# A change to a kernel

A Trainium2 kernel in raw Bass. Each change is traced through the code before it is run; then its result is given, and at the end why.

## The inputs

From the reference program:

~~~python
D_MODEL = 1024
BATCH = 1
SEQ = 1024
DEPTH = 2
HEAD_DIM = 64
N_MIXERS = 2
A_Q_HEADS = 16
A_KV_HEADS = 4
A_HALF_WINDOW = 128
B_GROUPS = ((128, 1), (512, 4), (2048, 16))
B_Q_HEADS = 8
B_KV_HEADS = 2
D_FF = -(-8 * D_MODEL // (3 * 256)) * 256
A_QKV = (A_Q_HEADS + 2 * A_KV_HEADS) * HEAD_DIM
B_QKV = len(B_GROUPS) * (B_Q_HEADS + 2 * B_KV_HEADS) * HEAD_DIM
A_OUT = A_Q_HEADS * HEAD_DIM
B_OUT = B_Q_HEADS * HEAD_DIM
N_A_LAYERS = (DEPTH + 1) // 2
N_B_LAYERS = DEPTH // 2
RMS_EPS = 1e-6
NEG = -1e30
DEPTH_2 = 1
MIX_WIDTH = D_MODEL
SSM_WIDTH = MIX_WIDTH // 2
CONV_WIDTH = MIX_WIDTH - SSM_WIDTH
SSM_GROUP = 16
SSM_N_GROUPS = SSM_WIDTH // SSM_GROUP
SSM_STATE = 64
CONV_HEAD_DIM = 64
CONV_N_HEADS = CONV_WIDTH // CONV_HEAD_DIM
CONV_K = 3
DT_MIN = 0.001
DT_MAX = 0.1
EPS = 1e-6
IN_COLS = 2 * SSM_WIDTH + 4 * CONV_WIDTH
_drawn_inputs = setup_inputs
def setup_inputs(seed=0):
    out = dict(first_inputs(seed))
    for name, value in second_inputs(seed + 1).items():
        if name != "x":
            out[name + "_2"] = value
    return out
def setup_inputs(seed=0):
    import zlib
    import numpy as np
    out = dict(_drawn_inputs(seed))
    spreads = {}
    factors = {'norm_mix': 4.277,
     'a_sink': 62.376,
     'norm_gain_2': 3.372,
     'ssm_a_re_2': 64.0,
     'ssm_a_im_2': 49.672,
     'ssm_log_dt_2': 51.712,
     'ssm_b_re_2': 64.0,
     'ssm_b_im_2': 64.0,
     'ssm_c_re_2': 64.0,
     'ssm_c_im_2': 64.0,
     'ssm_d_2': 3.426,
     'b_glu_2': 200.0,
     'final_norm_gain_2': 23.882}
    for name, (base, spread) in spreads.items():
        noise = np.random.default_rng([zlib.crc32(name.encode()), seed]).standard_normal(out[name].shape)
        drawn = base * np.exp(spread * noise) if base else spread * noise
        out[name] = jnp.asarray(drawn.astype(out[name].dtype))
    for name, factor in factors.items():
        out[name] = (out[name] * factor).astype(out[name].dtype)
    return out
~~~

## The kernel

This version passes the check below. Parts that the changes do not touch are left out, as marked.

~~~python
from contextlib import ExitStack
import concourse.bass as bass
import numpy as np
from concourse import mybir
F32 = mybir.dt.float32
F32R = mybir.dt.float32r
ALU = mybir.AluOpType
ACT = mybir.ActivationFunctionType
P = 128
D = 1024
S = 1024
KC = D // P
ST = S // P
HALF = 512
# ... lines 15 to 28 left out
class Unit:
    def __init__(self, layer, head, group, dil, chunks, first, pad, slope):
        self.layer, self.head, self.group, self.dil = layer, head, group, dil
        self.chunks = chunks
        self.first = first
# ... lines 34 to 109 left out
    use = Ledger()
# ... lines 111 to 197 left out
def two_blocks_kernel(nc, x, x_rows, c, ada_tiles, columns, ffn_w_in, ffn_w_out, a_tiles, a_w_out, a_sink,
# ... lines 199 to 203 left out
    with ctx:
        def sb(name, shape, dt=F32):
            return ctx.enter_context(nc.sbuf_tensor(name, shape, dt))
        def sem(name):
            return ctx.enter_context(nc.semaphore(name))
        with ExitStack() as parts:
            def part(name, shape):
                return parts.enter_context(nc.sbuf_tensor(name, shape, F32R))
# ... lines 212 to 240 left out
        psum = ctx.enter_context(nc.psum_tensor("psum", [P, 4096], F32))
        acc = [psum[:, 1024 * d:1024 * d + 1024] for d in range(4)]
# ... lines 243 to 251 left out
        for layer, (n_out, width, keys, vals) in enumerate(((8, 384, S, 8), (12, 256, S + P, 9))):
            o_, q_, k_, vt_, v_, s_, p_, b_, d_, e_ = places(
                n_out * S, 4 * S, 2 * keys, keys, 2 * vals * DH, 8 * width, 8 * width, 8 * width, width, 0 if layer == 0 else P)
# ... lines 255 to 308 left out
        bank = {"a": psum[:, 3072:3584], "b": psum[:, 3584:4096], "c": psum[:, 2048:2560], "e": psum[:, 2560:3072]}
# ... lines 310 to 395 left out
        scores_ready = sem("scores_ready")
        scores_read = sem("scores_read")
# ... lines 398 to 453 left out
        lag_used = sem("lag_used")
        gained_last = sem("gained_last")
        x_spilled = [sem(f"x_spilled{k}") for k in range(KC)]
        h2_ready = sem("h2_ready")
        var5_ready = sem("var5_ready")
        var_ready = sem("var_ready")
        tile_high = sem("tile_high")
        tile_split = sem("tile_split")
        u_step = sem("u_step")
        y_high_ready = sem("y_high_ready")
        y_split = sem("y_split")
        turned_high = sem("turned_high")
        turned_split = sem("turned_split")
        stored = sem("stored")
        block = ctx.enter_context(nc.Block())
        win_rows = [ffn_w_in[l].rearrange("(k p) n -> p k n", p=P) for l in range(2)]
        wout_rows = [ffn_w_out[l].rearrange("(f p) n -> p f n", p=P) for l in range(2)]
        wo_rows = [a_w_out[0].rearrange("(k p) n -> p k n", p=P), b_w_out[0].rearrange("(k p) n -> p k n", p=P)]
        x_columns = x_rows.rearrange("(k p) t -> p k t", p=P)
        in2_rows = w_in_2[0].rearrange("(k p) n -> p k n", p=P)
        glu_rows = w_glu_2[0].rearrange("(k p) n -> p k n", p=P)
        out2_rows = w_out_2[0].rearrange("(k p) n -> p k n", p=P)
        def acc_number(name):
            return ACC[name][:2]
        def product_number(f, s, name):
            return 7 * s + (147 * f + PRODUCTS.index(name) - 6)
        def operand_number(f, s, turn, name):
            return 7 * s + (151 * f + turn.index(name) - 2)
        def first_number(f, name):
            return 151 * f + FIRST_TURN.index(name) + 1
        def combined_number(f, s, name):
            return 4 * s + (84 * f + COMBINED.index(name) - 3)
        def kept_number(f, s, name):
            return 4 * s + (84 * f + KEPT.index(name) - 3)
        def added_number(f, s, name):
            return 4 * s + (84 * f + ADDED.index(name) - 3)
        def read_by(last):
            if last[0] == "downs":
                return down_done, KC * STEPS * (last[1] + 1)
            if last[0] == "product":
                return product_done, product_number(last[1], STEPS - 1, last[2])
            if last[0] in ("kv", "q0", "q1"):
                return proj_ready[1], bank_use(1, last[0] + "1", last[1]) + 1
            if last[0] == "u step":
                return u_step, last[1] + 1
            d, number = acc_number(last)
            return acc_ready[d], number
        def tile_parts(name):
            s = WTS[name][0]
            return wpair[s][:, 0:1024], w_low[s][:, 1024:2048], w_low[s][:, 0:1024]
        def first_place(what, half):
            at = S * ("kv", "q0", "q1").index(what) + HALF * half
            return psum[:, at:at + HALF]
        def squared(n, k):
            return last_squares[k] if n == 6 else hT[:, k, :]
        def split_at(t, last):
            u, n = t // 8, t % 8
            if u + 1 < last and n in (1, 4):
                return ("q0" if n == 1 else "q1"), u + 1
            if u + 2 < last and n == 7:
                return "kv", u + 2
            if u + 1 == last and n in (1, 2, 3) and n < (3 if u < 4 else 4):
                return "wo", int(u >= 4), n - 1
            return None
        def alone(t):
            return t // 8 in (3, 9)
        def s_place(t):
            lay = LAY[UNITS[t // 8].layer]
            if not alone(t):
                return lay["s"][:, t % 2]
# ... lines 524 to 531 stand in the diff
        def as_f32(ap):
            return ap.bitcast(F32)
        def half_of(ap, half, dil):
            return in_sequence(ap, dil)[:, :, HALF * half // dil:HALF * (half + 1) // dil]
        def by_dilation(ap, dil):
            return ap.rearrange("p (a r) -> p r a", r=dil)
        def in_sequence(ap, dil):
            return ap.rearrange("p (r a) -> p r a", r=dil)
        @block.sync
        def _(sp):
            def into(name):
                s, last, _ = WTS[name]
                if last:
                    done, number = read_by(last)
                    sp.wait_ge(done, number)
                return wpair[s], w_landed[s]
            def load(name, rows, k):
                w, landed = into(name)
                sp.dma_start(w[:, :].rearrange("p (k n) -> p k n", k=k), rows).then_inc(landed, 16)
            def load_tile(name, rows, k):
                w, landed = into(name)
                sp.dma_start(w[:, 0:1024].rearrange("p (k n) -> p k n", k=k), rows).then_inc(landed, 16)
            def load_mix(what, u):
                w, landed = into((what, u))
                tiles, first = (a_tiles, 0) if u < 4 else (b_tiles, 4)
                sp.dma_start(w[:, 0:1024], tiles[3 * (u - first) + ("kv", "q0", "q1").index(what)]).then_inc(landed, 16)
            def load_steps(f, following):
                lasts, _ = WTS[("ffn", f)]
                def part(name, s, ahead=0):
                    row, col = RAW.index(name) % 2, RAW.index(name) // 2
                    sp.dma_start(part_raw[name].rearrange("p (k n) -> p k n", k=4),
                                 win_rows[f][:, 4 * row:4 * row + 4, bass.ds(P * s + (FF * col + P * ahead), P)]).then_inc(part_landed[name], 16)
                def down(h, s):
                    sp.dma_start(down_raw[h].rearrange("p (f n) -> p f n", f=1),
                                 wout_rows[f][:, bass.ds(s, 1), HALF * h:HALF * h + HALF]).then_inc(down_landed[h], 16)
                def step(s, first=False, last=None):
                    if not last:
                        if not first:
                            sp.wait_ge(combined, combined_number(f, s, "S1"))
                            part("A21", s + 1)
                    if not first:
                        sp.wait_ge(down_done, 8 * s + (176 * f - 8))
                        down(1, s - 1)
                    if not last:
                        sp.wait_ge(product_done, product_number(f, s, "P1"))
                        part("A11", s, ahead=1)
                        sp.wait_ge(product_done, product_number(f, s, "P2"))
                        part("A12", s + 1)
                        if first:
                            sp.wait_ge(combined, combined_number(f, s, "S1"))
                            part("A21", s + 1)
                        sp.wait_ge(part_split, operand_number(f, s, OPERANDS, "A22"))
                        part("A22", s + 1)
                    if last:
                        last(0)
                    sp.wait_ge(down_done, 8 * s + (176 * f - 4))
                    down(0, s)
                    if last:
                        last(1)
                done, number = read_by(lasts[1])
                sp.wait_ge(done, number)
                for name in FIRST_TURN:
                    part(name, 0)
                done, number = read_by(lasts[0])
                sp.wait_ge(done, number)
                for h in range(2):
                    down(h, 0)
                for name in ("A21", "A22"):
                    sp.wait_ge(part_split, first_number(f, name))
                    part(name, 1)
# ... lines 602 to 695 left out
        def _(pool):
# ... lines 697 to 723 left out
            def bias_tables(u):
                a = UNITS[u]
                lay = LAY[a.layer]
                w = P * a.chunks
                src = lay["dist16"] if a.dil == 16 else lay["dist"]
                if u % 4 >= 2 or u >= 6:
                    pool.wait_ge(scores_read, 32 * (u - 1))
# ... lines 731 to 869 left out
            for j in range(TB):
                cmul(cpow[:, 0, :, j + 1, :], cpow[:, 1, :, j + 1, :], cpow[:, 0, :, j, :], cpow[:, 1, :, j, :], turns(a_r, GC), turns(a_i, GC), minus=True)
            nc.gpsimd.memset(phase[:, 0, :, 0:1], 1.0)
            after(nc.gpsimd.memset(phase[:, 1, :, 0:1], 0.0))
            for k in range(7):
                n = 2 ** k
                tr, ti = turn_r[:, 16 * k:16 * k + 16], turn_i[:, 16 * k:16 * k + 16]
                for at in range(0, n, 32):
                    m = min(32, n - at)
                    cmul(phase[:, 0, :, n + at:n + at + m], phase[:, 1, :, n + at:n + at + m],
                         phase[:, 0, :, at:at + m], phase[:, 1, :, at:at + m], turns(tr, m), turns(ti, m))
            nc.gpsimd.memset(lag_, 0.0).then_inc(powers_ready, 1)
            pool.wait_ge(powers_ready, 1)
            for half in range(2):
                pool.wait_ge(lag_ready, half + 1)
                for i in range(TB):
                    pool.dma_start(lag[GC * i:GC * i + GC, NP * half:NP * half + NP, GC * i:P],
                                   by_lag[half].rearrange("p g j h -> p g (j h)")[:, :, 0:P - GC * i]).then_inc(lag_landed, 16)
        @block.tensor
        def _(pe):
            def take(name):
                d, number, freed = ACC[name]
                if freed:
                    pe.wait_ge(acc_free[d], freed)
                return acc[d], acc_ready[d]
            def weights(name):
                s, _, landed = WTS[name]
                pe.wait_ge(w_landed[s], landed)
                return wpair[s]
            def dense(dst, chunks, w, src, first=True, last=True):
                for n, k in enumerate(chunks):
                    for t in range(2):
                        mm = nc.tensor.matmul(dst[:, HALF * t:HALF * t + HALF], w(k), src(k)[:, HALF * t:HALF * t + HALF],
                                              start=first and n == 0, stop=last and n == len(chunks) - 1)
                return mm
            def split_products(dst, chunks, high, low, src_high, src_low, wait=None, first=True, last=True, halves=range(2)):
                for n, k in enumerate(chunks):
                    if wait:
                        wait(k)
                    for w, srcs in ((high, (src_high, src_low)), (low, (src_high,))):
                        for m, src in enumerate(srcs):
                            for t in halves:
                                mm = nc.tensor.matmul(dst[:, HALF * t:HALF * t + HALF], w(k), src(k)[:, HALF * t:HALF * t + HALF],
                                                      start=first and n == 0 and w is high and m == 0,
                                                      stop=last and n == len(chunks) - 1 and w is low)
                return mm
            def spare_products(n, dst=psum[:, 3584:3840]):
                for _ in range(n):
                    nc.tensor.matmul(dst, ident[:, :], pick[:, 0:2, :], start=True, stop=True)
            def norm(n):
                dst, ready = take(("norm sum", n))
                spare_products(3 if n in (1, 3) else 8, psum[:, 0:256] if n == 2 else psum[:, 3584:3840])
                for t in range(ST):
                    if n in (1, 3) and t == 0:
                        pe.wait_ge(half_summed, 1 + n // 2)
                    if t == (ST // 2 if n in (1, 3) else 0):
                        pe.wait_ge(squares_summed, (KC - 1) * (norm_turn(n) + 1))
                    mm = nc.tensor.matmul(dst[:, t:t + 1], squared(n, 0)[:, P * t:P * t + P], ones[:, :], start=True, stop=True)
                mm.then_inc(ready, 1)
                if n == 6:
                    return
                dst, ready = take(("norm spread", n))
                spare_products(3)
                pe.wait_ge(rstd_ready, n + 1)
                for t in range(ST):
                    mm = nc.tensor.matmul(dst[:, P * t:P * t + P], rst[:, n, 4, t:t + 1].to_broadcast([P, P]), ident[:, :], start=True, stop=True)
                mm.then_inc(ready, 1)
                spare_products(8)
            def tile_of(name, k):
# ... lines 939 to 946 stand in the diff
                    if k == 0:
                        pe.wait_ge(proj_free[half], bank_use(half, use, u))
                    project_chunk(u, what, half, k, psum[:, HALF * half:HALF * half + HALF])
            def project_chunk(u, what, half, k, dst):
                high, low = tile_of((what, u), KC)
                rows = slice(HALF * half, HALF * half + HALF)
                nc.tensor.matmul(dst, high[:, k, :], hT_high[:, k, rows], start=k == 0, stop=False)
                nc.tensor.matmul(dst, high[:, k, :], h_low_mix[:, k, rows], start=False, stop=False)
                mm = nc.tensor.matmul(dst, low[:, k, :], hT_high[:, k, rows], start=False, stop=k == KC - 1)
                if k == KC - 1:
                    mm.then_inc(proj_ready[half], 1)
            def project_first(u):
                for k in range(KC):
                    if u == 0:
                        for n in range(k + 2 if k else 0, min(k + 3, KC)):
                            turn_x(n)
                    pe.wait_ge(h_ready, KC * 2 * UNITS[u].layer + k + 1)
                    for what in ("kv", "q0"):
                        for half in range(2):
                            project_chunk(u, what, half, k, first_place(what, half))
                for k in range(KC):
                    if k == 6:
                        turn_values(u)
                    for half in range(2):
                        project_chunk(u, "q1", half, k, first_place("q1", half))
            def turn_x(k):
                dst, ready = take(("xn", k))
                pe.wait_ge(scaled_ready, ST)
                for t in range(ST):
                    mm = nc.tensor.matmul(dst[:, P * t:P * t + P], x_start[:, t, P * k:P * k + P], scaled_ident[:, t, :], start=True, stop=True)
                mm.then_inc(ready, 1)
            def turn_values(u):
                lay = LAY[UNITS[u].layer]
                pe.wait_ge(proj_free[0], bank_use(0, "v", u))
                pe.wait_ge(proj_free[1], bank_use(1, "kv1", u) + (2 if u in (0, 4) else 1))
                if u == 4:
                    pe.wait_ge(pad_ready, 2)
                for n in range(UNITS[u].vtiles):
                    at = DH * n if n < ST else 3072
                    mm = nc.tensor.transpose(psum[:, at:at + DH], lay["vT"][0:DH, P * n:P * n + P], ident[0:DH, 0:DH])
                mm.then_inc(proj_ready[0], 1)
            def scores(t, pair):
                u, n = t // 8, t % 8
                a, lay = UNITS[u], LAY[UNITS[u].layer]
                if n == 0:
                    for half in range(2):
                        pe.wait_ge(proj_free[half], bank_use(half, f"q{pair}{half}", u) + 1)
                    pe.wait_ge(k_ready, 4 * (u + 1))
                lo, hi = a.window(n)
# ... lines 996 to 1003 stand in the diff
                    rows = slice(DH * (h % 2), DH * (h % 2) + DH)
                    nc.tensor.matmul(score_place(t, h)[:, lo:hi], lay["q"][rows, u % 2, h // 2, P * n:P * n + P],
                                     lay["k"][rows, u % 2, key + lo:key + hi], start=True, stop=True).then_inc(scores_ready, 1)
            def turn(t):
                u, n = t // 8, t % 8
                lay = LAY[UNITS[u].layer]
                pe.wait_ge(p_ready, t + 1)
                if t:
                    pe.wait_ge(pt_read, t)
                for m, (c, _) in enumerate(UNITS[u].parts(n)):
                    for h in range(4):
                        mm = nc.tensor.transpose(psum[:, 2048 + HALF * m + P * h:2048 + HALF * m + P * h + P],
                                                 s_place(t)[:, h, P * c:P * c + P], ident[:, :])
                mm.then_inc(pt_ready, 1)
            def outputs(t):
                u, n = t // 8, t % 8
                lay = LAY[UNITS[u].layer]
                parts = UNITS[u].parts(n)
                if n == 0:
                    pe.wait_ge(proj_free[0], bank_use(0, "v", u) + 1)
                pe.wait_ge(pt_read, t + 1)
                if t:
                    pe.wait_ge(o_read, t)
                for m, (_, vt) in enumerate(parts):
                    pt = lay["pt"][:, t % 2, HALF * m:HALF * m + HALF].rearrange("p (m r q) -> p r m q", m=2, r=2)
                    for r in range(2):
                        mm = nc.tensor.matmul(psum[DH * r:DH * r + DH, 3584:3840], lay["v"][:, u % 2, vt, :], pt[:, r],
                                              start=m == 0, stop=m == len(parts) - 1)
                mm.then_inc(o_ready, 1)
            def attention(first, last):
                if first:
                    _, freed = ACC[("mix", UNITS[first].layer)]
                    for d in range(2):
# ... lines 1037 to 1048 stand in the diff
                    if t + 1 < 8 * last:
                        scores(t + 1, 0)
                        scores(t + 1, 1)
                    if 8 * last - 8 <= t <= 8 * last:
                        turn(t - 1)
                    if first == 0 and t == 33:
                        first_output(range(2))
                    if t >= 8 * last - 8:
                        outputs(t - 2)
            def first_output(chunks):
                dst, ready = take(("wo", 0, 0)) if 0 in chunks else (acc[0], acc_ready[0])
                high, low = tile_of(("wo", 0, 0), KC)
                mm = split_products(dst, chunks, lambda k: high[:, k, :], lambda k: low[:, k, :], lambda k: o_high[0][k], lambda k: o_low[0][k],
                                    lambda k: pe.wait_ge(o_split, k + 1), 0 in chunks, KC - 1 in chunks)
                if KC - 1 in chunks:
                    mm.then_inc(ready, 1)
            def feed(l, f):
                _, freed = ACC[("ffn", l)]
                def by_chunk(ap):
                    return ap.rearrange("p (k n) -> p k n", k=4)
                def first_step():
                    for d in range(4):
                        if freed[d]:
                            pe.wait_ge(acc_free[d], freed[d])
                    for k in range(KC):
                        pe.wait_ge(h_ready, KC * (2 * l + 1) + k + 1)
                        names = ("A11", "A21") if k < 4 else ("A12", "A22")
                        pe.wait_ge(part_split, first_number(f, names[1]))
                        for dst, name in zip(acc, names):
                            high, low = by_chunk(part_high[name]), by_chunk(part_low[name])
                            mm = split_products(dst, [k], lambda k: high[:, k % 4, :], lambda k: low[:, k % 4, :], lambda k: hT_high[:, k, :],
                                                lambda k: h_low[:, k, :], None, k == 0, k == KC - 1)
                        if k % 4 == 3:
                            mm.then_inc(first_done, 1)
                def product(s, name, operand, dst, high_of, low_of, start=True):
                    pe.wait_ge(part_split, operand_number(f, s, OPERANDS, operand))
                    high, low = by_chunk(part_high[operand]), by_chunk(part_low[operand])
                    for k in range(4):
                        nc.tensor.matmul(bank[dst], high[:, k, :], high_of(k), start=start and k == 0, stop=False, skip_group_check=not start)
                        nc.tensor.matmul(bank[dst], high[:, k, :], low_of(k), start=False, stop=False, skip_group_check=not start)
                        mm = nc.tensor.matmul(bank[dst], low[:, k, :], high_of(k), start=False, stop=k == 3, skip_group_check=not start)
                    mm.then_inc(product_done, 1)
                def with_h(s, name, operand, dst, first, half):
                    rows = slice(HALF * half, HALF * half + HALF)
                    product(s, name, operand, dst, lambda k: hT_high[:, first + k, rows], lambda k: h_low[:, first + k, rows])
                def with_token(s, name, operand, dst, token, start=True):
                    product(s, name, operand, dst, lambda k: token_high[token][:, k, :], lambda k: token_low[token][:, k, :], start)
                def down(s, b, ms, first=False, places=(0, 1) * 4):
                    for m in ms:
                        h, before = m // 4, [n for n in range(m) if places[n] == places[m]]
                        if m == 0:
                            pe.wait_ge(hid_high_made, s + (STEPS * f + 1))
                        if m % 4 == 0:
                            pe.wait_ge(down_split, 2 * s + (2 * STEPS * f + 1 + h))
                        if before:
                            pe.wait_ge(down_added, 8 * s + (176 * f + before[-1] + 1))
                        elif not first and places[m] < 2:
                            pe.wait_ge(down_added, 8 * s + (176 * f + places[m] - 1))
                        cols = slice(P * (m % 4), P * (m % 4) + P)
                        dst, high, low = acc[places[m]], down_high[h][:, cols], down_low[h][:, cols]
                        for n, (w, src) in enumerate(((high, hid_high_at[b]), (low, hid_high_at[b]), (high, hid_low_at[b]))):
                            if m == 0 and n == 2:
                                pe.wait_ge(hid_parts, s + (STEPS * f + 1))
                            for t in range(2):
                                mm = nc.tensor.matmul(dst[:, HALF * t:HALF * t + HALF], w, src[:, t, :], start=n == 0, stop=n == 2)
                        mm.then_inc(down_done, 1)
                def step(s, b, first=False, last=False):
                    if not first:
                        pe.wait_ge(product_added, added_number(f, s - 1, "X1"))
                    with_h(s, "P1", "A11", "a", 0, 0)
# ... lines 1119 to 1156 left out
            def project_o(layer, m, chunks, tile, at):
                dst, ready = take(("wo", layer, m))
                high, low = tile_of(tile, chunks)
                wait = (lambda k: pe.wait_ge(o_split, KC * layer + k + 1)) if m == 0 else None
                for halves in ((range(2),) if m < KC - 1 else ((0,), (1,))):
                    split_products(dst, range(chunks), lambda k: high[:, k, at:at + P], lambda k: low[:, k, at:at + P],
                                   lambda k: o_high[layer][k], lambda k: o_low[layer][k], wait, halves=halves).then_inc(ready, 1)
# ... lines 1164 to 1171 left out
            for g, dil in enumerate((1, 4, 16)):
                dst, ready = take(("lse", g))
                for n in range(ST):
                    rows = arena[:, 12288 + 64 * g + 8 * n:12288 + 64 * g + 8 * n + 32]
                    for q in range(4):
                        if dil == 1:
                            if q != n // 2:
                                continue
                            cols, at = ident[:, :], P * (n % 2)
                        elif dil == 4:
                            if q // 2 != n % 2:
                                continue
# ... lines 1184 to 1190 left out
            def alpha(m, g):
                turn, place = 3 * m + g, alpha_place(m, g)
                if m == 0:
                    pe.wait_ge(share_split, g + 1)
                if turn > 1:
                    pe.wait_ge(alpha_read, turn - 1)
                for n, q in enumerate((0, 2, 1, 3)):
                    if n > 1:
                        pe.wait_ge(pick_step, 4 * turn + n - 1)
# ... lines 1200 to 1278 left out
            def z_with_lags(e):
                dst, ready = take(("z", e))
                high, low = tile_of(("z", e), KC)
                for k in range(KC):
                    mm = split_products(dst, [k], lambda k: high[:, k, :], lambda k: low[:, k, :], lambda k: hT_high[:, k, :],
                                        lambda k: h_low_mix[:, k, :], None, k == 0, k == KC - 1)
                    for n in (8 * e + k,) if e == 0 else (8 + 2 * k, 9 + 2 * k) if k < 4 else ():
                        if n % 4 == 0:
                            take(("lag", n // 4))
                        for r in range(2):
                            pair = lag_pair(n // 4, n % 4, r)
                        if n % 4 == 3:
                            pair.then_inc(acc_ready[2 + n // 4 % 2], 1)
# ... lines 1292 to 1434 left out
        def _(act):
# ... lines 1436 to 1578 left out
            def queries(u, m, half):
                a = UNITS[u]
                act.wait_ge(proj_ready[half], bank_use(half, f"q{m}{half}", u) + 1)
                src = psum[:, HALF * half:HALF * half + HALF] if u not in (0, 4) else first_place(f"q{m}", half)
                nc.scalar.activation(half_of(LAY[a.layer]["q"][:, u % 2, m, :], half, a.dil), by_dilation(src, a.dil), ACT.Copy,
                                     scale=1 / 8).then_inc(proj_free[half], 1)
            def exponentials(t):
                u, n = t // 8, t % 8
                a, lay = UNITS[u], LAY[UNITS[u].layer]
                ti = t if a.layer == 0 else t - 32
                lo, hi = a.window(n)
                if a.layer == 0:
# ... lines 1591 to 1597 left out
            def turned_copy(t):
# ... lines 1599 to 1603 left out
                nc.scalar.activation(LAY[UNITS[u].layer]["pt"][:, t % 2, 0:cols], psum[:, 2048:2048 + cols], ACT.Copy).then_inc(pt_read, 1)
# ... lines 1605 to 1631 left out
            def o_highs(layer, k):
                nc.scalar.activation(o_high[layer][k], LAY[layer]["oT"][:, k, :], ACT.Copy).then_inc(o_high_ready, 1)
# ... lines 1634 to 1783 left out
        def _(dve):
# ... lines 1785 to 1898 left out
            def feed(l, f):
# ... lines 1900 to 1904 left out
                def combine(s, name, first=False):
# ... lines 1906 to 1914 left out
                    elif name == "S1":
# ... lines 1916 to 2017 left out
                combine(1, "S3", first=True)
                low(1, "A11")
                token(0, "T3", "T2", "T3", slice(0, 4))
                token(1, "T2", "T2", "T1", slice(0, 2))
                for t in range(2):
                    dve.wait_ge(gate_ready, 2 * STEPS * f + t + 1)
                    dve.wait_ge(first_done, 2 * f + 2)
                    nc.vector.tensor_tensor(hid_raw[0][:, t, :], gate_half[:, t, :], acc[1][:, HALF * t:HALF * t + HALF], ALU.mult).then_inc(hid_made, 1)
                combine(1, "S2", first=True)
                combine(1, "S4", first=True)
                low(1, "A12")
                down_lows(0, 0)
                hidden_low(0, 0)
                token_lows(1, "T3")
                low(1, "S3")
                token(2, "T2", "T2", "T1", slice(2, 4))
                second_step()
                with dve.Fori(0, (STEPS - 4) // 2) as i:
                    for b in range(2):
                        step(2 * i + (2 + b), b)
                step(STEPS - 2, 0)
                if l == 1:
                    first, second = (vec[:, GAINS + 8 * n:GAINS + 8 * n + 8] for n in (4, 5))
                    nc.vector.tensor_tensor(gain[:, 4, :], first, first, ALU.mult)
                    nc.vector.tensor_tensor(gain[:, 5, :], first, second, ALU.mult).then_inc(gg_ready, 1)
                    dve.wait_ge(gg_ready, KC + 1)
                step(STEPS - 1, 2, last=True)
                tile_lows(("conv", 0, 0) if l else ("kv", 4))
                for m in range(KC):
                    add_down(STEPS - 1, m, acc[LAST_PLACES[m]])
                    if m == 0:
                        down_lows(STEPS - 1, 1)
                    if l == 0:
                        sum_squares(2, m - 1)
                    if l == 1 and m == 1:
                        tile_lows(("conv", 0, 1))
                    if l == 1 and m >= 5:
                        gained_low(m - 5)
            def keys_values(u, half):
                a, lay = UNITS[u], LAY[UNITS[u].layer]
                dve.wait_ge(proj_ready[half], bank_use(half, f"kv{half}", u) + 1)
                src = psum[:, HALF * half:HALF * half + HALF]
                for row in (0, DH):
                    dst = lay["k"][row:row + DH, u % 2, a.pad:a.pad + S]
                    nc.vector.tensor_copy(half_of(dst, half, a.dil), by_dilation(src[0:DH], a.dil)).then_inc(k_ready, 1)
                dst = lay["vT"][0:DH, a.pad:a.pad + S]
                nc.vector.tensor_copy(half_of(dst, half, a.dil), by_dilation(src[DH:P], a.dil)).then_inc(proj_free[half], 1)
            def values(u):
                a = UNITS[u]
                v = LAY[a.layer]["v"][:, u % 2]
                dve.wait_ge(proj_ready[0], bank_use(0, "v", u) + 1)
                if a.vtiles > ST:
                    nc.vector.tensor_copy(v[:, ST, :], psum[:, 3072:3072 + DH])
                nc.vector.tensor_copy(v[:, 0:ST, :].rearrange("p n d -> p (n d)"), psum[:, 0:HALF]).then_inc(proj_free[0], 1)
            def biased(t, pair):
                u, n = t // 8, t % 8
                a, lay = UNITS[u], LAY[UNITS[u].layer]
                ti = t if a.layer == 0 else t - 32
                lo, hi = a.window(n)
                if pair == 0:
                    if n == 0:
                        dve.wait_ge(bias_ready, 4 * (u + 1))
                    if t >= 2:
                        dve.wait_ge(pt_ready, t - 2 if alone(t) else t - 1)
                    if a.layer == 1 and a.chunks == 2:
                        if lo > 0:
                            nc.vector.memset(lay["s"][:, t % 2, :, 0:lo], 0.0)
                        if hi < P * a.chunks:
                            nc.vector.memset(lay["s"][:, t % 2, :, hi:P * a.chunks], 0.0)
                for h in (2 * pair, 2 * pair + 1):
                    e = 4 * t + h
                    start = sink[:, 4 * a.head + h:4 * a.head + h + 1] if a.layer == 0 else LOWEST
                    dve.wait_ge(scores_ready, e + 1)
                    nc.vector.tensor_tensor_reduce(out=s_place(t)[:, h, lo:hi], in0=score_place(t, h)[:, lo:hi], in1=lay["bias"][:, u % 2, h, lo:hi],
                                                   scale=1.0, scalar=start, op0=ALU.add, op1=ALU.max,
                                                   accum_out=stat_m[:, ti, h:h + 1]).then_inc(scores_read, 1)
                if pair == 0:
                    return
                dve.wait_ge(scores_read, 4 * t + 4)
                nc.vector.tensor_scalar(stat_n[:, ti, :], stat_m[:, ti, :], -1.0, None, ALU.mult).then_inc(max_ready, 1)
                if a.layer == 0:
                    dve.wait_ge(max_ready, t + 1)
                    nc.vector.tensor_tensor(stat_s[:, t, 0, :], sink[:, 4 * a.head:4 * a.head + 4], stat_n[:, t, :], ALU.add).then_inc(sink_ready, 1)
            def normalised(t):
                u, n = t // 8, t % 8
                a, lay = UNITS[u], LAY[UNITS[u].layer]
                ti = t if a.layer == 0 else t - 32
                lo, hi = a.window(n)
                dve.wait_ge(exp_ready, t + 1)
                total = stat_l[:, ti, :]
                if a.layer == 0:
                    total = stat_s[:, t, 2, :]
                    after(nc.vector.tensor_tensor(total, stat_l[:, t, :], stat_s[:, t, 1, :], ALU.add))
                after(nc.vector.reciprocal(stat_i[:, ti, :], total))
                for h in range(4):
                    s = s_place(t)[:, h, lo:hi]
                    ins = nc.vector.tensor_scalar(s, s, stat_i[:, ti, h:h + 1], None, ALU.mult)
                ins.then_inc(p_ready, 1)
            def outputs(t):
                u, n = t // 8, t % 8
                a, lay = UNITS[u], LAY[UNITS[u].layer]
                m = 4 * a.group + 2 * a.head if a.layer == 1 else 2 * a.head
                dve.wait_ge(o_ready, t + 1)
                dst, rows = lay["oT"][:, m:m + 2, :], psum[:, 3584:3840].rearrange("p (m q) -> p m q", m=2)
                if a.dil == 1:
                    dst = dst[:, :, P * n:P * n + P]
                elif a.dil == 4:
                    dst = dst.rearrange("p m (a r) -> p m r a", r=4)[:, :, n // 2, P * (n % 2):P * (n % 2) + P]
                else:
                    dst = dst.rearrange("p m (a r) -> p m r a", r=16)[:, :, 2 * n:2 * n + 2, :]
                    rows = rows.rearrange("p m (r a) -> p m r a", r=2)
                nc.vector.tensor_copy(dst, rows).then_inc(o_read, 1)
            def attention(first, last):
                tile_lows(("q1", first))
                keys_values(first, 0)
                keys_values(first, 1)
                values(first)
                tile_lows(("kv", first + 1))
                for t in range(8 * first, 8 * last + 3):
                    u, n = t // 8, t % 8
                    if n == 5 and u + 1 < last:
                        values(u + 1)
                    if t < 8 * last:
                        biased(t, 0)
                    if 8 * first < t < 8 * last - 8:
                        normalised(t - 1)
                    if t < 8 * last:
                        biased(t, 1)
                    if 8 * last - 8 <= t <= 8 * last:
                        normalised(t - 1)
                    if 8 * first <= t - 2 < 8 * last - 10:
                        outputs(t - 2)
                    if t > 8 * last - 8:
                        outputs(t - 3)
                    for k in ({32: (0, 1), 33: (2,)}.get(t, ()) if first == 0 else ()):
                        o_lows(0, k)
                    if n in (1, 3) and u + 1 < last:
                        keys_values(u + 1, n // 2)
                    name = split_at(t, last)
                    if name:
                        tile_lows(name)
                    if t < 23 and n != 1:
                        piece(7 * u + (0, 2, 3, 4, 5, 6, 7).index(n))
                    if t == 36:
                        dve.wait_ge(cond_ready, 2)
                    if 36 <= t < 68:
                        late_piece(t - 36)
            def o_lows(layer, k):
                dve.wait_ge(o_high_ready, KC * layer + k + 1)
                nc.vector.tensor_tensor(o_low[layer][k], LAY[layer]["oT"][:, k, :], as_f32(o_high[layer][k]), ALU.subtract).then_inc(o_split, 1)
# ... lines 2168 to 2495 left out
    for i, (shape, dtype) in enumerate(_OUTS):
# ... lines 2497 to 2501 left out
~~~

## The check

Each version is built for the chip and then run in the instruction-level simulator with its race detector on. The run must end, and the outputs must be finite and agree with the reference within bounds. A version can fail by a data race, a semaphore race, a deadlock, NaN or inf, wrong values, a read of memory that it has not written, or a refusal by the build. The simulator fills memory that was never written with NaN and refuses most reads of bytes that still belong to an earlier tile.

## Change 1, to the kernel above

~~~diff
--- before.py
+++ after.py
@@ -524,8 +524,11 @@
             n = t % 8 % 3
             return lay["s"][:, n - 1] if n else lay["third"]
         def score_place(t, h):
-            at = (0 if alone(t) and h >= 2 else S) + HALF * (h % 2)
-            return psum[:, at:at + HALF]
+            if t < 32 or alone(t):
+                at = (0 if alone(t) and h >= 2 else S) + HALF * (h % 2)
+                return psum[:, at:at + HALF]
+            at = S + HALF * (h % 2) + 256 * (h // 2)
+            return psum[:, at:at + 256]
         def alpha_place(m, g):
             at = 2048 + S * ((3 * m + g) % 2)
             return psum[:, at:at + S]
@@ -939,8 +942,8 @@
                 pe.wait_ge(tile_split, SPLITS.index(name) + 1)
                 _, high, low = tile_parts(name)
                 return (v.rearrange("p (k n) -> p k n", k=k) for v in (high, low))
-            def project(u, slot):
-                for i in range(3 * slot, 3 * slot + 3):
+            def project(u, pieces):
+                for i in pieces:
                     if i == 28:
                         turn_values(u)
                     what, half, use, k = piece_of(u, i)
@@ -996,8 +999,8 @@
                 key = P * n + a.first + a.pad
                 for h in (2 * pair, 2 * pair + 1):
                     e = 4 * t + h
-                    if alone(t) and (h >= 2 or n):
-                        if n:
+                    if a.layer == 1 or (alone(t) and (h >= 2 or n)):
+                        if n or not alone(t) or h < 2:
                             pe.wait_ge(scores_read, e - 3)
                     elif e >= 2:
                         pe.wait_ge(scores_read, e - 1)
@@ -1037,12 +1040,21 @@
                         pe.wait_ge(acc_free[d], freed[d])
                 project_first(first)
                 for t in range(8 * first, 8 * last - 8):
+                    u, n = t // 8, t % 8
                     scores(t, 0)
-                    project(t // 8 + 1, 2 * (t % 8))
+                    if first and n:
+                        scores(t, 1)
+                        if t - 2 >= 8 * first:
+                            outputs(t - 2)
+                        project(u + 1, range(6 * n, 6 * n + 4))
+                        turn(t - 1)
+                        project(u + 1, range(6 * n + 4, 6 * n + 6))
+                        continue
+                    project(u + 1, range(6 * n, 6 * n + 3))
                     scores(t, 1)
                     if t - 2 >= 8 * first:
                         outputs(t - 2)
-                    project(t // 8 + 1, 2 * (t % 8) + 1)
+                    project(u + 1, range(6 * n + 3, 6 * n + 6))
                     if t > 8 * first:
                         turn(t - 1)
                 for t in range(8 * last - 9, 8 * last + 2):
~~~

### Trace

1. The hunks, in order.
- `score_place`: for t >= 32 and not `alone(t)`, heads go to `S + HALF * (h % 2) + 256 * (h // 2)`, 256 columns wide.
- `project(u, slot)` takes a range of pieces.
- `scores`: every layer 1 tile waits for `scores_read` at e - 3, except h >= 2 at n = 0 of an alone unit.
- `attention`: for first > 0 and n > 0, the order becomes both score pairs, `outputs(t - 2)`, four pieces, `turn(t - 1)`, two pieces. Otherwise the old order stays.

2. Shapes. The layer table gives layer 1 a width of 256, and `bias_tables` uses `P * a.chunks`. `biased` clears `hi:P * a.chunks` for chunks == 2. With windows of at most 256 columns, `[:, lo:hi]` fits the new 256-column slice. h0 has columns 1024-1279, h1 1536-1791, h2 1280-1535, h3 1792-2047. The column ranges are disjoint and nothing runs out of bounds.

3. Banks. One bank holds 512 fp32 values. Columns 1024-1535 are bank 2 and 1536-2047 are bank 3. So h0 and h2 share bank 2, and h1 and h3 share bank 3. Each score matmul has `start=True, stop=True`, so clearing the written bits of the bank loses no partial sum.

4. Column reuse. Could a matmul overwrite scores that are still unread? With e = 4t + h, the read of (t - 1, h) is number 4(t - 1) + h + 1 = e - 3. At t = 41, h = 0, e = 164: the wait is for 161, and the read of tile 40, h = 0 (e = 160) raises `scores_read` to 161. The same columns are therefore ordered, for h = 2 likewise (e = 166, wait 163, read e = 162). The data of one head is safe.

5. Bank reuse. Is the matmul ordered against reads of the other head in the same bank? Take t = 41 in the new branch. PE issues h0 (e = 164, bank 2), h1 (e = 165, bank 3), then h2 (e = 166, bank 2). The wait before h2 is `scores_read` >= 163. On DVE, `biased(41, 0)` waits `scores_ready` >= 165, which the h0 matmul raises, and then reads columns 1024-1279 of bank 2 by `tensor_tensor_reduce`. That read makes `scores_read` 165. PE needs only 163, so the h2 matmul may write bank 2 while DVE reads h0 from bank 2.

6. Does another edge close this? Between h0 and h2 of tile 41, PE has only the h1 and h2 score matmuls, with waits 162 and 163. Both can be met before DVE reaches its read of h0 at tile 41. The wait `pe.wait_ge(k_ready, ...)` applies at n == 0 only. The old wait was e - 1 = 165, exactly the read of h0 of the same tile, which was the previous user of the same bank. That edge has gone. On the DVE side, `scores_ready` >= 165 asks only for h0 to be written, not h2. So neither direction is ordered.

7. The same across tiles: h0 of tile 42 (e = 168) waits for 165, the read of h0 of tile 41. The read of h2 of tile 41 is number 167, in the same bank. PE's preceding turn in trip 41 is `turn(40)`, waiting `p_ready` >= 41. DVE gives that in `normalised(40)`, which stands between `biased(41, 0)` and `biased(41, 1)`. So that wait does not imply the h2 read of tile 41. The `project` waits on `proj_free` stand only at pieces with k == 0 and, in `turn_values`, at i == 28, and cannot cover every trip.

8. Does sharing a bank matter with disjoint columns? The Trainium skill's page on PSUM says that a TensorE write and a VectorE read in one bank and 32-partition quadrant at the same time raise a collision, disjoint columns included, and that reads then return wrong data. Both accesses here cover all 128 partitions, so every quadrant is shared. A semaphore must guard by bank, and step 6 shows that none does.

9. Old layout as a control. Layer 0 keeps one head per bank with the e - 1 wait: h2 at t = 8 (e = 34) waits for 33, the read of h0 (e = 32). In alone units h >= 2 goes to banks 0 and 1, with e - 3 naming, for n > 0, the last user of that bank. Those paths stay bank-exclusive; only non-alone layer 1 tiles, and the step to t = 72, lose it.

10. Start of layer 1. `project_first(4)` puts q0 at columns 1024-2047. `scores(32, 0)` waits `proj_free` of both halves past the q0 use, and pair 1 waits for q1. The `scores_read` waits at t = 32 are 125 to 128, all from layer 0. At this point nothing is overwritten.

11. Deadlock from the new order? At t = 41, `outputs(39)` needs `pt_read` 40, from `turn(39)` in trip 40. `scores(41, 1)` needs at most 164, read in DVE trip 40, whose `normalised(39)` needs no later PE work. `turn(40)` needs `normalised(40)`, which follows `biased(41, 0)`; its scores are already issued, and its `pt_ready` >= 40 comes from `turn(39)`. Piece 7 of kv0 stands before the turn at n = 1. `turn_values` at i == 28 now follows `turn(t - 1)` at n = 4, ahead of `values` at n == 5. Pieces 23 and 47, which end queries, now follow a turn; the ACT loop that consumes them is left out, so that ordering stays unjudged. The printed engines show no cycle.

12. Piece coverage. For n = 0: 0-2, then 3-5. For n = 1: 6-9, then 10-11. For n = 7: 42-45, then 46-47. All 48 pieces occur once, in order, so the accumulation chains stay whole.

13. Weighing. Values, columns and the printed waits hold together; the bank sharing of steps 5 to 7 does not. It is met at the first layer 1 tile that runs ahead of DVE, and the absent edge exists on every schedule. The expected failure is a PSUM bank conflict between the score matmul of h2 and the DVE read of h0. The remaining doubt is whether the detector judges by bank or by bytes.

Verdict before the run: it fails with a data race (chance of passing: 23 in 100).

### Result

The version failed with a data race.

~~~text
PsumBankConflict: PSUM bank conflict (core 0): PE WRITE(psum) and the earlier DVE READ(psum) both use PSUM bank 2, partitions 0-31, and nothing orders them: the earlier instruction is DVE instruction #1458 and engine PE is only synchronized with DVE instructions through #1456.
Prior Instruction I-14472 : DVE TENSOR_TENSOR_REDUCE_ADD_MAX wait:S[scores_ready]>=129 out=[dt.float32@arena_set+21056:[[28928, 128], [1, 192]], dt.float32@arena_set+27520:[[28928, 128], [1, 1]]] in=[dt.float32@psum_set+1088:[[4096, 128], [1, 192]], dt.float32@arena_set+25152:[[28928, 128], [1, 192]], -300000000000000000000000000000000000000, 1] isa_opcode=174 verify=True op_name=TENSOR_TENSOR_REDUCE_ADD_MAX rd1_en=True subdim=0 shape=CustomDveShape.TTSS imm2=0.0 row=2 perf_max=0 stateful=False 
Current Instruction I-4928 :  PE Matmult wait:S[scores_read]>=127 out=[dt.float32@psum_set+1344:[[4096, 128], [1, 192]]] in=[dt.float32@arena_set+16448:[[28928, 64], [1, 192]], dt.float32@arena_set+13312:[[28928, 64], [1, 128]]] start_tensor_calc=True stop_tensor_calc=True tile_size=(64, 128) tile_position=(0, 0)  update:S[scores_ready]++1
~~~

## Trying a fix

Step 5 names this fault and step 6 confirms it. The message shows it at tile 32: DVE's h0 read (`scores_ready` >= 129, column 1088) against PE's h2 write (`scores_read` >= 127, which is e - 3 for e = 130, column 1344), both in bank 2.

~~~diff
--- before.py
+++ after.py
@@ -1000,6 +1000,6 @@
                 for h in (2 * pair, 2 * pair + 1):
                     e = 4 * t + h
-                    if a.layer == 1 or (alone(t) and (h >= 2 or n)):
-                        if n or not alone(t) or h < 2:
+                    if (alone(t) and (h >= 2 or n)) or (a.layer == 1 and n and h >= 2):
+                        if n:
                             pe.wait_ge(scores_read, e - 3)
                     elif e >= 2:
@@ -2100,5 +2100,5 @@
                     e = 4 * t + h
                     start = sink[:, 4 * a.head + h:4 * a.head + h + 1] if a.layer == 0 else LOWEST
-                    dve.wait_ge(scores_ready, e + 1)
+                    dve.wait_ge(scores_ready, e + 3 if a.layer == 1 and n and pair == 0 and not alone(t) else e + 1)
                     nc.vector.tensor_tensor_reduce(out=s_place(t)[:, h, lo:hi], in0=score_place(t, h)[:, lo:hi], in1=lay["bias"][:, u % 2, h, lo:hi],
                                                    scale=1.0, scalar=start, op0=ALU.add, op1=ALU.max,
~~~

At n == 0, e - 1 orders every reuse of a bank, tile 72 included. At n > 0, e - 1 on h0 and h1 clears both banks, and e + 3 holds DVE until h2 and h3 are written. The four matmuls stay adjacent and can finish without a read of their own tile, so no printed cycle appears. The left-out ACT loop against pieces moved behind `turn` is the main remaining risk. Chance of passing: 81 in 100.

The patched version passed the check.

The run confirms that the two edits remove the conflict without a deadlock; the patched version was not run on a chip. They cure the fault and keep the new placement and order. Given up: DVE's h0 read no longer overlaps the h2 write, nor the next tile's h0 write the h2 read. The forecast's "e - 1 orders every reuse of a bank" is false at tile 72: h2 and h3, in banks 0 and 1, wait for no `scores_read`. Its sentence on n > 0 holds only for layer 1 tiles that are not alone: tiles 73 to 79, with one head per bank, keep e - 3 on PE and e + 1 on DVE.

## Why change 1 failed

The rule is that PSUM is guarded by bank and quadrant, not by column. The Trainium skill's page on PSUM reports a collision error and wrong reads for a TensorE write with a VectorE read in one bank and quadrant, disjoint columns included, so a run on a chip could go wrong; no chip run is shown. Before the change, e - 1 named the last read of the bank.

The trace in hindsight. Steps 5 to 8 decided it, and they hold. Step 5 worked in the new branch at t = 41. The run met the fault at t = 32, which step 10 examined only for overwriting and where three pieces stand between the pairs.

Step 11's "Piece 7 of kv0" and "Pieces 23 and 47, which end queries" rest on `piece_of`, whose lines are left out. The patched version keeps those pieces where the change put them, and its run ended.

The result settles step 13's doubt, "whether the detector judges by bank or by bytes": the message names bank 2 for disjoint columns.

To carry over. When two PSUM regions share a 512-column bank and a quadrant, check that each TensorE write is ordered, before or after, against every VectorE or ScalarE access of that bank and quadrant, not just against those of its own columns.
